# A change to a kernel

A Trainium2 kernel in Tile for eight cores. Each change is traced through the code before it is run; then its result is given, and at the end why.

## The inputs

From the reference program:

~~~python
D_MODEL = 1024
BATCH = 1
SEQ = 2048
DEPTH = 1
CHUNK = 64
GMLP_BLOCK = 128
SB_QBLOCK = 128
MIX_WIDTH = D_MODEL
WIDTH_A = MIX_WIDTH // 2
WIDTH_B = MIX_WIDTH - WIDTH_A
HEAD_DIM = 64
HEADS_A = WIDTH_A // HEAD_DIM
HEADS_B = WIDTH_B // HEAD_DIM
IN_WIDTH = 3 * WIDTH_A + 4 * WIDTH_B
DEEPNORM_ALPHA = (2 * DEPTH) ** 0.25
DEEPNORM_BETA = (8 * DEPTH) ** -0.25
LN_EPS = 1e-5
kernel_name = "hybrid_gmlp_stickbreaking_deepnorm_adaln"
_first_inputs = setup_float32
_narrow_inputs = setup_float32
_drawn_inputs = setup_float32
def setup_float32(seed: int = 0) -> dict:
    key = jax.random.key(0)
    ks = jax.random.split(key, 12)
    f32 = jnp.float32
    x = jax.random.normal(ks[0], (BATCH, SEQ, D_MODEL), f32)
    c = jax.random.normal(ks[1], (BATCH, D_MODEL), f32)
    w_ada = jax.random.normal(ks[2], (DEPTH, D_MODEL, 3 * D_MODEL), f32) * (0.1 * D_MODEL ** -0.5)
    b_ada = jax.random.normal(ks[3], (DEPTH, 3 * D_MODEL), f32) * 0.02
    w_in = jax.random.normal(ks[4], (DEPTH, D_MODEL, IN_WIDTH), f32) * D_MODEL ** -0.5
    ln_v_g = 1.0 + 0.02 * jax.random.normal(ks[5], (DEPTH, WIDTH_A), f32)
    ln_v_b = 0.02 * jax.random.normal(ks[6], (DEPTH, WIDTH_A), f32)
    w_spatial = jax.random.normal(ks[7], (DEPTH, HEADS_A, GMLP_BLOCK, GMLP_BLOCK), f32) * GMLP_BLOCK ** -0.5
    b_spatial = 1.0 + 0.02 * jax.random.normal(ks[8], (DEPTH, HEADS_A, GMLP_BLOCK), f32)
    w_out = jax.random.normal(ks[9], (DEPTH, MIX_WIDTH, D_MODEL), f32) * (MIX_WIDTH ** -0.5 * DEEPNORM_BETA)
    ln_g = 1.0 + 0.02 * jax.random.normal(ks[10], (DEPTH, D_MODEL), f32)
    ln_b = 0.02 * jax.random.normal(ks[11], (DEPTH, D_MODEL), f32)
    return {"x": x, "c": c, "w_ada": w_ada, "b_ada": b_ada, "w_in": w_in,
            "ln_v_g": ln_v_g, "ln_v_b": ln_v_b, "w_spatial": w_spatial, "b_spatial": b_spatial,
            "w_out": w_out, "ln_g": ln_g, "ln_b": ln_b}
def setup_float32(seed=0):
    import zlib
    import numpy as np
    out = dict(_first_inputs(seed))
    spreads = {}
    factors = {'b_ada': 4.771,
     'ln_v_g': 8.0,
     'ln_v_b': 8.0,
     'b_spatial': 8.0,
     'ln_g': 2.923,
     'ln_b': 2.83}
    for name, (base, spread) in spreads.items():
        noise = np.random.default_rng([zlib.crc32(name.encode()), seed]).standard_normal(out[name].shape)
        drawn = base * np.exp(spread * noise) if base else spread * noise
        out[name] = __import__('jax').numpy.asarray(drawn.astype(out[name].dtype))
    for name, factor in factors.items():
        out[name] = (out[name] * factor).astype(out[name].dtype)
    return out
def setup_float32(seed=0):
    out = dict(_narrow_inputs(seed))
    wider = {'ln_v_g': 6.09, 'ln_v_b': 5.61, 'b_spatial': 5.46, 'ln_g': 3.28, 'ln_b': 3.29}
    for name, times in wider.items():
        mean = out[name].mean()
        out[name] = (mean + times * (out[name] - mean)).astype(out[name].dtype)
    return out
def setup_float32(seed=0):
    import zlib
    import numpy as np
    out = dict(_drawn_inputs(seed))
    spreads = {}
    factors = {}
    for name, (base, spread) in spreads.items():
        noise = np.random.default_rng([zlib.crc32(name.encode()), seed]).standard_normal(out[name].shape)
        drawn = base * np.exp(spread * noise) if base else spread * noise
        out[name] = __import__('jax').numpy.asarray(drawn.astype(out[name].dtype))
    for name, factor in factors.items():
        out[name] = (out[name] * factor).astype(out[name].dtype)
    return out
def setup_inputs():
    return {k: jnp.asarray(v).astype(jnp.bfloat16) for k, v in setup_float32(0).items()}
~~~

## The kernel

This version passes the check below.

~~~python
import concourse.bass as bass
import concourse.tile as tile
from concourse import mybir
from concourse.libnrt import PhysicalAddress
from concourse.replica_groups import get_dma_mask_from_physical, logical_to_physical_core_id
BF = mybir.dt.bfloat16
F32 = mybir.dt.float32
I32 = mybir.dt.int32
AF = mybir.ActivationFunctionType
OP = mybir.AluOpType
AX = mybir.AxisListType
ET = mybir.EngineType
CHUNKS = [(0, 512), (512, 512), (1024, 512), (1536, 256), (1792, 256)]
EXCH = [
    (0, 1024, 1, 2, None),
    (1024, 512, 2, 1, None),
    (1536, 256, 3, 1, 0),
    (1792, 256, 4, 1, 32),
]
GROUPS = [list(range(8))]
ALPHA = 2.0 ** 0.25
ALPHA_HI = 1.1875
EPS = 1e-5
def input_shard_spec():
    ax = ("core_a", "core_b", "hbm")
    return {
        "w_ada": (None, None, ax),
        "b_ada": (None, ax),
        "ln_v_g": (None, ax),
        "ln_v_b": (None, ax),
        "w_spatial": (None, ax, None, None),
        "b_spatial": (None, ax, None),
    }
def to_rank0(tc, cc, sem, dst, src, acquire=None, count=1):
    for arm in tc.SwitchCoreId([ET.Pool]):
        me = arm.logical % 8
        phys = [logical_to_physical_core_id(arm.logical - me + r, arm.node_id_4) for r in range(8)]
        masks = [get_dma_mask_from_physical(p, phys[0]) for p in phys]
        pa = PhysicalAddress.from_phys(phys[0], node_id=arm.node_id_4)
        cc.remote_dma(dst[:, me, :], src, remote_sem=sem, pid=pa.pnc, routing_id=pa.rid, dma_engine_mask=masks[me])
        if me == 0 and acquire is not None:
            cc.wait_inc(sem, count * sum(m.bit_count() for m in masks), acquire=[acquire])
def kernel(tc: tile.TileContext, ins: dict, outs: list) -> None:
    nc = tc.nc
    with (
        tc.sbuf_pool(name="const", bufs=1) as cp,
        tc.sbuf_pool(name="work", bufs=3) as wp,
        tc.psum_pool(name="ps", bufs=1) as pp,
        tc.manual_schedule(engines={ET.PE, ET.Activation, ET.DVE, ET.SP, ET.Pool}),
    ):
        body(tc, nc, ins, outs, cp, wp, pp)
def body(tc, nc, ins, outs, cp, wp, pp):
    out = outs[0]
    mm = nc.tensor.matmul
    dve = nc.vector
    act = nc.scalar
    x = ins["x"][0]
    w_in = ins["w_in"][0]
    w_out = ins["w_out"][0]
    early = tc.sbuf_pool(name="early", bufs=1)
    ep = early.__enter__()
    crow = cp.tile([8, 128], BF, name="crow")
    bada = cp.tile([3, 128], BF, name="bada")
    wada = ep.tile([128, 8, 384], BF, name="wada")
    nc.scalar.dma_start(out=crow[:], in_=ins["c"][0].rearrange("(k p) -> k p", p=128))
    nc.scalar.dma_start(out=bada[:], in_=ins["b_ada"][0].rearrange("(j p) -> j p", p=128))
    nc.sync.dma_start(out=wada[:], in_=ins["w_ada"][0].rearrange("(k p) n -> p k n", p=128))
    wt = ep.tile([128, 8, 448], BF, name="wt")
    w_in_v = w_in.rearrange("(k p) n -> p k n", p=128)
    def load_w(i, sec):
        return nc.sync.dma_start(out=wt[:, :, i * 64 : (i + 1) * 64], in_=w_in_v[:, :, bass.ds(pid * 64 + sec * 512, 64)])
    pid = nc.partition_id()
    xown = ep.tile([128, 4, 512], BF, name="xown")
    x_v = x.rearrange("(c t p) d -> p c t d", c=4, t=4)
    for c, n in ((0, 1), (1, 3)):
        nc.sync.dma_start(
            out=xown[:, c : c + n, :],
            in_=x_v[:, c : c + n, bass.ds(pid // 2, 1), bass.ds((pid % 2) * 512, 512)].rearrange("p c t d -> p (c t) d"),
        )
    load_w(0, 3)
    load_w(1, 4)
    ones = cp.tile([128, 128], BF, name="ones")
    dve.memset(ones[:], 1.0)
    ident = cp.tile([128, 128], BF, name="ident")
    nc.gpsimd.memset(ident[:], 0.0)
    nc.gpsimd.affine_select(out=ident[:], in_=ident[:], pattern=[[-1, 128]], compare_op=OP.not_equal,
                            fill=1.0, base=0, channel_multiplier=1)
    modall = cp.tile([128, 8, 3], F32, name="modall")
    xT = cp.tile([128, 4, 8, 512], BF, name="xT")
    ccx_ = tc.collective(replica_groups=GROUPS, shared_outs=[modall[:], xT[:]], sems=5)
    ccx = ccx_.__enter__()
    cs = cp.tile([128, 16, 32], BF, name="cs")
    nc.gpsimd.memset(cs[:], 1.0)
    nc.gpsimd.affine_select(out=cs[:], in_=cs[:], pattern=[[1, 16], [-1, 32]], compare_op=OP.is_gt, fill=0.0, base=0, channel_multiplier=0)
    tri = cp.tile([128, 128], BF, name="tri")
    nc.gpsimd.memset(tri[:], -1.0)
    nc.gpsimd.affine_select(out=tri[:], in_=tri[:], pattern=[[-1, 128]], compare_op=OP.is_ge,
                            fill=0.0, base=0, channel_multiplier=1)
    neg = cp.tile([128, 128], BF, name="neg")
    nc.gpsimd.memset(neg[:], 0.0)
    nc.gpsimd.affine_select(out=neg[:], in_=neg[:], pattern=[[1, 128]], compare_op=OP.is_gt,
                            fill=-1.0e30, base=0, channel_multiplier=-1)
    keep = cp.tile([128, 128], BF, name="keep")
    nc.gpsimd.memset(keep[:], 1.0)
    nc.gpsimd.affine_select(out=keep[:], in_=keep[:], pattern=[[1, 128]], compare_op=OP.is_gt,
                            fill=0.0, base=0, channel_multiplier=-1)
    kT = cp.tile([128, 2048], BF, name="kT")
    qT = cp.tile([128, 2048], BF, name="qT")
    kq2 = cp.tile([128, 2, 2048], BF, name="kq2")
    vv = cp.tile([128, 16, 64], BF, name="vv")
    mh = cp.tile([128, 16], F32, name="mh")
    dve.memset(mh[:], -0.5)
    eps16 = cp.tile([128, 1], F32, name="eps16")
    dve.memset(eps16[:], EPS / 256.0)
    warm = cp.tile([1, 1], F32, name="warm")
    dve.memset(warm[:], 0.0)
    act.activation(warm[:], warm[:], AF.Softplus)
    warmp = pp.tile([128, 512], F32, name="warmp", tag="pc", bufs=1)
    for _ in range(24):
        mm(warmp[:, 0:128], ones[:], ones[:], start=True, stop=True)
    ptc = pp.tile([128, 8], BF, name="ptc", tag="misc", bufs=1)
    nc.tensor.transpose(ptc[:], crow[:], ident[:8, :8])
    cT = cp.tile([128, 8], BF, name="cT")
    dve.tensor_copy(cT[:], ptc[:])
    pm = pp.tile([128, 3], F32, name="pm", tag="misc", bufs=1)
    modf = modall[:].rearrange("p r f -> p (r f)")
    def tr_pe(c):
        px = pp.tile([128, 4, 128], BF, name="px", tag="px", bufs=2)
        for k in range(4):
            nc.tensor.transpose(px[:, k, :], xown[:, c, k * 128 : (k + 1) * 128], ident[:])
        mine = ep.tile([128, 4, 128], BF, name=f"xmine{c}")
        return mine, dve.tensor_copy(mine[:], px[:])
    def tr_send(c, mine):
        inc = ccx.remote_dma_broadcast_einops(xT[:, c], mine[:].rearrange("p a b -> p (a b)"), remote_sem=ccx.sems[c],
                                              repeat="R p f -> S p R f")
        ccx.wait_inc(ccx.sems[c], inc, acquire=[xT[:, c]])
    def xcols(c, k):
        return xT[:, c, k // 4 : 8 : 2, (k % 4) * 128 : (k % 4) * 128 + 128]
    def xrows(t, k):
        return xT[:, t // 4, (t % 4) * 2 + k // 4, (k % 4) * 128 : (k % 4) * 128 + 128]
    modr = cp.tile([128, 3], F32, name="modr")
    for j in range(3):
        mm(pm[:, j : j + 1], bada[:], ident[:3, j : j + 1], start=True, stop=False)
        for k in range(8):
            mm(pm[:, j : j + 1], wada[:, k, j * 128 : (j + 1) * 128], cT[:, k : k + 1], start=False, stop=(k == 7))
        if j == 1:
            mine0, _ = tr_pe(0)
    dve.tensor_copy(modr[:], pm[:])
    inc = ccx.remote_dma_broadcast_einops(modall[:], modr[:], remote_sem=ccx.sems[4], repeat="R p f -> S p R f")
    ccx.wait_inc(ccx.sems[4], inc, acquire=[modall[:]])
    tr_send(0, mine0)
    for c in range(1, 4):
        mine, gate_inst = tr_pe(c)
        tr_send(c, mine)
    late_loads = [load_w(4, 0), load_w(5, 1), load_w(6, 5), load_w(2, 2), load_w(3, 6)]
    tc.add_manual_dep(late_loads[0].ins, gate_inst.ins.name,
                      mybir.DependencyInfo(mybir.DependencyClass.Sync, mybir.DependencyReason.DATA), reason="queue order")
    lnvg = cp.tile([128, 64], BF, name="lnvg")
    lnvb = cp.tile([128, 64], BF, name="lnvb")
    wsp = cp.tile([128, 128], BF, name="wsp")
    bsp = cp.tile([128, 1], BF, name="bsp")
    nc.sync.dma_start(out=lnvg[:], in_=ins["ln_v_g"][0].partition_broadcast(128))
    nc.sync.dma_start(out=lnvb[:], in_=ins["ln_v_b"][0].partition_broadcast(128))
    nc.sync.dma_start(out=wsp[:], in_=ins["w_spatial"][0, 0])
    nc.sync.dma_start(out=bsp[:], in_=ins["b_spatial"][0, 0].rearrange("(p o) -> p o", o=1))
    wo = cp.tile([128, 8, 1024], BF, name="wo")
    nc.sync.dma_start(out=wo[0:64], in_=w_out[0:512, :].rearrange("(h p) n -> p h n", p=64))
    nc.sync.dma_start(out=wo[64:128], in_=w_out[512:1024, :].rearrange("(h p) n -> p h n", p=64))
    xr = cp.tile([128, 1024], BF, name="xr")
    for e in (2, 3):
        q0, n, _, nsub, slots = EXCH[e]
        p0 = slots
        nc.sync.dma_start(out=xr[p0 : p0 + n // 8, :], in_=x[bass.ds(pid * (n // 8) + q0, n // 8), :])
    xres = {}
    for e, u in ((0, 0), (0, 1), (1, 0)):
        q0, n = EXCH[e][:2]
        t_ = xres[e, u] = cp.tile([128, 512], BF, name=f"xres{e}{u}")
        for g in range(2):
            nc.sync.dma_start(out=t_[g * 64 : (g + 1) * 64, :], in_=x[bass.ds(pid * (n // 8) + q0 + u * 64, 64), g * 512 : (g + 1) * 512])
    lns = {}
    for G in (2, 4):
        P, NW = 128 // G, 1024 // G
        for nm in ("ln_g", "ln_b"):
            dst = lns[nm, G] = cp.tile([128, NW], BF, name=f"{nm}{G}")
            for g in range(G):
                nc.sync.dma_start(out=dst[g * P : (g + 1) * P, :], in_=ins[nm][0, g * NW : (g + 1) * NW].partition_broadcast(P))
    ida = []
    pairs = {}
    def late_consts():
        nc.gpsimd.memset(kT[64:128, :], 0.0)
        for b in (64, 96):
            v = kT[b : b + 16, :].rearrange("p (t f) -> p t f", f=128)
            nc.gpsimd.affine_select(out=v, in_=v, pattern=[[-1, 16], [0, 128]], compare_op=OP.not_equal,
                                    fill=-1.0, base=0, channel_multiplier=1)
        for i, val in enumerate((ALPHA_HI, ALPHA - ALPHA_HI)):
            a = cp.tile([128, 128], BF, name=f"ida{i}")
            nc.gpsimd.tensor_scalar(a[:], ident[:], val, None, OP.mult)
            ida.append(a)
        for key, G, val in ((2, 2, 0.5), (4, 4, 0.25), (0, 4, 1.0 / 1024)):
            pr = pairs[key] = cp.tile([128, 128], F32, name=f"pair{key}")
            nc.gpsimd.memset(pr[:], 0.0)
            for g in range(1 - G, G):
                nc.gpsimd.affine_select(out=pr[:], in_=pr[:], pattern=[[-1, 128]], compare_op=OP.not_equal,
                                        fill=val, base=g * (128 // G), channel_multiplier=1)
    for k in range(8):
        mm(warmp[:, 0:384], ones[:], wada[:, k, :], start=True, stop=True)
    shT = cp.tile([128, 8], BF, name="shT")
    sc1 = cp.tile([128, 8], F32, name="sc1")
    dve.tensor_scalar(sc1[:], modf[:, 8:16], 1.0, None, OP.add)
    dve.tensor_copy(shT[:], modf[:, 0:8])
    ws = cp.tile([128, 8, 448], BF, name="ws")
    def scale_w(lo, hi, eng):
        for k in range(8):
            eng.tensor_scalar(ws[:, k, lo:hi], wt[:, k, lo:hi], sc1[:, k : k + 1], None, OP.mult)
    scale_w(0, 128, dve)
    colb = cp.tile([128, 2], F32, name="colb")
    def col_bias(g, f):
        pb = pp.tile([128, 1], F32, name="pb", tag="misc", bufs=1)
        for k in range(8):
            mm(pb[:], wt[:, k, g * 128 : (g + 1) * 128], shT[:, k : k + 1], start=(k == 0), stop=(k == 7))
        dve.tensor_copy(colb[:, g : g + 1], pb[:])
    zs = cp.tile([128, 2048], BF, name="zs")
    ug = cp.tile([128, 16, 128], BF, name="ug")
    fill = []
    L = {}
    def add(cost, f):
        fill.append((cost, f))
    def unit_col(c, g):
        cols = slice(c * 512, (c + 1) * 512)
        p = [None]
        def step(k):
            def f():
                if k == 0:
                    p[0] = pp.tile([128, 512], F32, name="pcol", tag="pp", bufs=2)
                mm(p[0][:], ws[:, k, g * 128 : (g + 1) * 128], xcols(c, k), start=(k == 0), stop=(k == 7))
                if k == 7:
                    L["col", g, c] = True
                    if g == 0:
                        dve.tensor_scalar(qT[0:64, cols], p[0][0:64, :], colb[0:64, 0:1], 0.125, OP.add, OP.mult)
                        if c < 2:
                            act.activation(kT[0:64, cols], p[0][64:128, :], AF.Identity, bias=colb[64:128, 0:1])
                        else:
                            dve.tensor_scalar(kT[0:64, cols], p[0][64:128, :], colb[64:128, 0:1], None, OP.add)
                        dve.tensor_copy(kq2[64:128, 1, cols], qT[0:64, cols])
                        dve.tensor_copy(kq2[64:128, 0, cols], kT[0:64, cols])
                    else:
                        dve.tensor_scalar(zs[:, cols], p[0][:], colb[:, 1:2], 0.5, OP.add, OP.mult)
            return f
        for k in range(8):
            add(512, step(k))
    rowb = cp.tile([128, 192], F32, name="rowb")
    def unit_row(t):
        p = [None]
        def step(j, k):
            def f():
                if j == 0 and k == 0:
                    p[0] = pp.tile([128, 2, 192], F32, name="prow", tag="pp", bufs=2)
                mm(p[0][:, j, :], xrows(t + j, k), ws[:, k, 256:448], start=(k == 0), stop=(k == 7))
                if k == 7:
                    if j == 1:
                        rb = rowb[:].unsqueeze(1)
                        dve.tensor_tensor(ug[:, t : t + 2, :], p[0][:, :, 0:128], rb[:, :, 0:128].to_broadcast([128, 2, 128]), OP.add)
                        dve.tensor_tensor(vv[:, t : t + 2, :], p[0][:, :, 128:192], rb[:, :, 128:192].to_broadcast([128, 2, 64]), OP.add)
            return f
        for j in range(2):
            for k in range(8):
                add(192, step(j, k))
    shB = ep.tile([128, 8, 128], BF, name="shB")
    def bias_rows():
        pbr = pp.tile([128, 192], F32, name="pbr", tag="pc", bufs=1)
        for k in range(8):
            mm(pbr[:], shB[:, k, :], wt[:, k, 256:448], start=(k == 0), stop=(k == 7))
        dve.tensor_copy(rowb[:], pbr[:])
    def bias_z():
        col_bias(1, None)
    lp = [None]
    def gate_diag():
        dg = L["dg"] = ep.tile([128, 8, 128], BF, name="dg")
        for j in range(8):
            dve.tensor_scalar(dg[:, j, :], ident[:], modf[:, 16 + j : 17 + j], None, OP.mult)
    gb = L["gb"] = cp.tile([128, 1024], BF, name="gb")
    def gate_rows(n):
        pg = pp.tile([128, 512], F32, name="pg", tag="misc", bufs=1)
        mm(pg[:], ones[:], L["dg"][:, n * 4 : n * 4 + 4, :], start=True, stop=True)
        dve.tensor_scalar(gb[:, n * 512 : (n + 1) * 512], pg[:], 1.0, None, OP.add)
    def late_loads2():
        early.__exit__(None, None, None)
        late = tc.sbuf_pool(name="late", bufs=1, reuse_waits="tile")
        lp[0] = late.__enter__()
        L["pool"] = late
        pass
    def scale_wo(i):
        h, s = i // 2, slice((i % 2) * 512, (i % 2) * 512 + 512)
        (nc.gpsimd if i % 4 == 3 else dve).tensor_tensor(wo[:, h, s], wo[:, h, s], L["gb"][:, s], OP.mult)
    mixT = cp.tile([128, 2048], BF, name="mixT")
    def gmlp_a():
        l = lp[0]
        act.activation(ug[:, :, 64:128], ug[:, :, 64:128], AF.Gelu_apprx_tanh)
        act.activation(ug[:, :, 0:64], ug[:, :, 0:64], AF.Gelu_apprx_tanh)
    def gmlp_stats():
        l = lp[0]
        va = ug[:, :, 64:128]
        st = l.tile([128, 2, 16], F32, name="st")
        sqf = l.tile([128, 16, 64], F32, name="sqf")
        dve.tensor_reduce(st[:, 0, :], va, AX.X, OP.add)
        dve.tensor_tensor(sqf[:], va, va, OP.mult)
        dve.tensor_reduce(st[:, 1, :], sqf[:], AX.X, OP.add)
        stall = l.tile([128, 8, 32], F32, name="stall")
        with tc.collective(replica_groups=GROUPS, shared_outs=[stall[:]], sems=1) as cc:
            inc = cc.remote_dma_broadcast_einops(stall[:], st[:].rearrange("p a b -> p (a b)"), remote_sem=cc.sems[0],
                                                 repeat="R p f -> S p R f")
            cc.wait_inc(cc.sems[0], inc, acquire=[stall[:]])
        nc.gpsimd.memset(wsp[0:64, 64:128], 0.0)
        for G in (2, 4):
            nc.gpsimd.tensor_scalar(lns["ln_g", G][:], lns["ln_g", G][:], 1.0 / 16.0, None, OP.mult)
        bspf = l.tile([128, 1], F32, name="bspf")
        nc.gpsimd.tensor_copy(bspf[:], bsp[:])
        L["bspf"] = bspf
        L["wspT"] = l.tile([128, 128], BF, name="wspT")
        L["pgate"] = l.tile([128, 16, 64], BF, name="pgate")
        L["stall"] = stall
    def gmlp_b():
        l = lp[0]
        stall = L["stall"]
        va = ug[:, :, 64:128]
        gp = nc.gpsimd
        h4 = l.tile([128, 4, 32], F32, name="h4")
        h2 = l.tile([128, 2, 32], F32, name="h2")
        tot = l.tile([128, 32], F32, name="tot")
        gp.tensor_tensor(h4[:], stall[:, 0:4, :], stall[:, 4:8, :], OP.add)
        gp.tensor_tensor(h2[:], h4[:, 0:2, :], h4[:, 2:4, :], OP.add)
        gp.tensor_tensor(tot[:], h2[:, 0, :], h2[:, 1, :], OP.add)
        gp.tensor_scalar(tot[:], tot[:], 1.0 / 512.0, None, OP.mult)
        mu = tot[:, 0:16]
        var = l.tile([128, 16], F32, name="var")
        rstd = l.tile([128, 16], F32, name="rstd")
        gp.tensor_tensor(var[:], mu, mu, OP.mult)
        gp.tensor_tensor(var[:], tot[:, 16:32], var[:], OP.subtract)
        gp.tensor_scalar(var[:], var[:], 0.0, EPS, OP.max, OP.add)
        gp.tensor_tensor(rstd[:], var[:], mh[:], OP.pow)
        L["vst"] = (mu, rstd)
        L["vh"] = l.tile([128, 16, 64], F32, name="vh")
        L["vhb"] = l.tile([128, 16, 64], BF, name="vhb")
    def gmlp_v(step):
        vh, vhb = L["vh"], L["vhb"]
        mu, rstd = L["vst"]
        B3 = [128, 16, 64]
        if step == 0:
            dve.tensor_tensor(vh[:], ug[:, :, 64:128], mu.unsqueeze(2).to_broadcast(B3), OP.subtract)
        elif step == 1:
            dve.tensor_tensor(vhb[:], vh[:], rstd[:].unsqueeze(2).to_broadcast(B3), OP.mult)
        elif step == 2:
            dve.tensor_tensor(vhb[:], vhb[:], lnvg[:].unsqueeze(1).to_broadcast(B3), OP.mult)
        else:
            dve.tensor_tensor(vhb[:], vhb[:], lnvb[:].unsqueeze(1).to_broadcast(B3), OP.add)
    def gmlp_w():
        pw = pp.tile([128, 128], BF, name="pw", tag="px", bufs=2)
        nc.tensor.transpose(pw[:], wsp[:], ident[:])
        dve.tensor_copy(L["wspT"][:], pw[:])
    def gmlp_mix(h):
        pg_ = L["pgate"]
        pmx = pp.tile([128, 8, 64], F32, name="pmx", tag="px", bufs=2)
        mm(pmx[:], L["wspT"][:], L["vhb"][:, h * 8 : (h + 1) * 8, :], start=True, stop=True)
        dve.scalar_tensor_tensor(pg_[:, h * 8 : (h + 1) * 8, :], pmx[:], L["bspf"][:], ug[:, h * 8 : (h + 1) * 8, 0:64],
                                 OP.add, OP.mult)
    def gmlp_t(h):
        pg_ = L["pgate"]
        pt = pp.tile([64, 8, 128], BF, name="pt", tag="px", bufs=2)
        for j in range(8):
            nc.tensor.transpose(pt[:, j, :], pg_[:, h * 8 + j, :], ident[:])
        cols = slice(h * 1024, (h + 1) * 1024)
        dve.tensor_tensor(mixT[0:64, cols], pt[:].rearrange("p a b -> p (a b)"), zs[0:64, cols], OP.mult)
    def silu(c):
        cols = slice(c * 512, (c + 1) * 512)
        th = wp.tile([128, 512], F32, name="th", bufs=4)
        act.activation(th[:], zs[:, cols], AF.Tanh)
        dve.scalar_tensor_tensor(zs[:, cols], th[:], 1.0, zs[:, cols], OP.add, OP.mult)
    col_bias(0, None)
    unit_col(0, 0)
    for _, f in fill:
        f()
    fill.clear()
    gate_diag()
    add(0, lambda: ccx_.__exit__(None, None, None))
    unit_col(1, 0)
    add(0, lambda: dve.tensor_copy(shB[:], shT[:].unsqueeze(2).to_broadcast([128, 8, 128])))
    unit_col(2, 0)
    add(0, lambda: scale_w(256, 448, dve))
    unit_col(3, 0)
    add(1536, bias_rows)
    unit_row(0)
    unit_row(2)
    unit_row(4)
    add(0, lambda: scale_w(128, 256, nc.gpsimd))
    add(512, lambda: gate_rows(0))
    unit_row(6)
    add(512, lambda: gate_rows(1))
    add(0, late_consts)
    unit_row(8)
    add(0, bias_z)
    for t in range(10, 16, 2):
        unit_row(t)
    add(0, late_loads2)
    add(-5000, gmlp_a)
    unit_col(0, 1)
    add(0, gmlp_stats)
    for c in (1, 2):
        unit_col(c, 1)
    add(0, gmlp_b)
    unit_col(3, 1)
    total = sum(c for c, _ in fill)
    sps = {}
    pcs = {}
    def colsum_mm(batch):
        for c, t in batch:
            d = max(0, t - 4 * c)
            if t == 4 * c:
                pcs[c] = pp.tile([128, 128], F32, name="pc", tag=("pc", "misc")[c % 2], bufs=1)
            for g in range(d, 4):
                mm(pcs[c][32 * g : 32 * g + 32, :], cs[:, t, :], sps[c, t][:, (g - d) * 128 : (g - d + 1) * 128], start=(t == 4 * c),
                   stop=(t == (g if c == 0 else 4 * c - 1)))
    def colsum_out(c):
        if True:
            pc = pcs[c]
            hi = wp.tile([128, 128], BF, name="hi", bufs=2)
            lo = wp.tile([128, 128], BF, name="lo", bufs=2)
            dve.tensor_copy(hi[:], pc[:])
            dve.tensor_tensor(lo[:], pc[:], hi[:], OP.subtract)
            for g in range(4):
                cols = slice(c * 512 + g * 128, c * 512 + g * 128 + 128)
                dve.tensor_copy(qT[64:96, cols], hi[32 * g : 32 * g + 32, :])
                dve.tensor_copy(qT[96:128, cols], lo[32 * g : 32 * g + 32, :])
    def order(c):
        return [*range(4 * c, 4 * c + 4), *range(0, 4 * c)]
    batches = [[(c, t) for t in order(c)[b : b + 4]] for c in range(4) for b in range(0, 4 * c + 4, 4)]
    done = 0.0
    nwo = 0
    for i, batch in enumerate(batches):
        c = batch[0][0]
        if batch[0][1] == 4 * c:
            slack = 1500
            while ("col", 0, c) not in L or slack > 0:
                slack -= 0 if ("col", 0, c) not in L else fill[0][0]
                cost, f = fill.pop(0)
                f()
                done += cost
        pzs = []
        for j, (c, t) in enumerate(batch):
            off = max(0, t - 4 * c) * 128
            pz = pp.tile([128, 512], F32, name="pzA", tag=("px", "pz")[j % 2], bufs=2)
            if j % 2 == 0:
                kk, qq = kT[0:64, :], qT[0:64, :]
            else:
                kk, qq = kq2[64:128, 0, :], kq2[64:128, 1, :]
            mm(pz[:, off:], kk[:, t * 128 : (t + 1) * 128], qq[:, c * 512 + off : (c + 1) * 512], start=True, stop=True)
            pzs.append(pz)
        for (c, t), pz in zip(batch, pzs):
            off = max(0, t - 4 * c) * 128
            sp = cp.tile([128, 512 - off], BF, name=f"sp_{c}_{t}")
            sps[c, t] = sp
            act.activation(sp[:], pz[:, off:], AF.Softplus)
            if t >= 4 * c:
                dve.tensor_tensor(sp[:, 0:128], sp[:, 0:128], keep[:], OP.mult)
        for b in {1: (0,), 3: (1, 2), 5: (3, 4), 7: (5, 6), 9: (7, 8)}.get(i, ()):
            colsum_mm(batches[b])
        for b in {1: (0,), 3: (2,), 7: (5,)}.get(i, ()):
            colsum_out(batches[b][0][0])
        goal = total * (i + 1) / len(batches)
        while fill and done < goal:
            cost, f = fill.pop(0)
            f()
            done += cost
        if i >= 5:
            for _ in range(3):
                if nwo < 16:
                    scale_wo(nwo)
                    nwo += 1
    for _, f in fill:
        f()
    while nwo < 16:
        scale_wo(nwo)
        nwo += 1
    gmlp_w()
    colsum_mm(batches[-1])
    colsum_out(3)
    recvs, ys, ydst = [], [], []
    base = 0
    xTf = xT[:].rearrange("p a b c -> p (a b c)")
    for e, ex in enumerate(EXCH):
        recvs.append(lp[0].tile([128, 8, ex[1] // 8], BF, name=f"recv{e}"))
    for e, ex in enumerate(EXCH):
        NW = ex[1]
        ys.append(lp[0].tile([128, NW], BF, name=f"y{e}"))
        ydst.append(xTf[:, base : base + 8 * NW].rearrange("p (r n) -> p r n", r=8))
        base += 8 * NW
    cc_ = tc.collective(replica_groups=GROUPS, shared_outs=[*(r[:] for r in recvs), *ydst], sems=2 * len(EXCH))
    cc = cc_.__enter__()
    def a2a(e):
        q0, n = EXCH[e][:2]
        src = mixT[:, q0 : q0 + n].rearrange("p (s f) -> p s f", s=8)
        inc = cc.remote_dma_broadcast_einops(recvs[e][:], src, remote_sem=cc.sems[e], rearrange="R p S f -> S p R f")
        cc.wait_inc(cc.sems[e], inc, acquire=[recvs[e][:]])
    def av(k, t, w, off):
        q0, n = CHUNKS[k]
        h = n // 2
        last = t == order_k(k)[-1]
        if t * 128 == q0:
            L["po", k] = pp.tile([128, 256], F32, name="po", tag=("pc", "misc")[k % 2], bufs=1)
        po = L["po", k]
        for g in range(2):
            o = max(off - g * h, 0)
            if o < h:
                mm(po[64 * g : 64 * g + 64, o:h], vv[:, t, :], w[:, g * h + o : g * h + h], start=(t * 128 == q0),
                   stop=(t == 1 + 2 * g if k == 0 else last))
        if last:
            c0, c1 = slice(q0, q0 + h), slice(q0 + h, q0 + n)
            dve.tensor_copy(mixT[64:128, c0], po[0:64, 0:h])
            dve.tensor_tensor(mixT[64:128, c1], po[64:128, 0:h], zs[64:128, c1], OP.mult)
            L["evac", k] = dve.tensor_tensor(mixT[64:128, c0], mixT[64:128, c0], zs[64:128, c0], OP.mult)
            for e, ex in enumerate(EXCH):
                if ex[2] == k and e > 0:
                    a2a(e)
    pys = {}
    def dims(e):
        sb = EXCH[e][1] // 8 // EXCH[e][3]
        G = 128 // sb
        return sb, G, 1024 // G
    def residual(e, u=0):
        sb, G, NW = dims(e)
        p0 = EXCH[e][4]
        py = pys[e, u] = pp.tile([128, 512], F32, name="py", tag="px", bufs=2)
        for i in range(2):
            for g in range(G):
                mm(py[g * sb : (g + 1) * sb, 0:NW], ida[i][0:64, p0 : p0 + sb], xr[0:64, g * NW : (g + 1) * NW], start=(i == 0), stop=False)
    def outproj(e, u=0):
        sb, G, NW = dims(e)
        l = lp[0]
        if e < 2:
            pys[e, u] = pp.tile([128, 512], F32, name="py", tag="px", bufs=2)
        py = pys[e, u]
        for h in range(8):
            for g in range(G):
                mm(py[g * sb : (g + 1) * sb, 0:NW], recvs[e][:, h, u * sb : (u + 1) * sb], wo[:, h, g * NW : (g + 1) * NW],
                   start=(e < 2 and h == 0), stop=(h == 7))
        mv = L["mv", e, u] = l.tile([128, 2], F32, name=f"mv{e}{u}")
        if e == 3:
            sq = l.tile([128, NW], F32, name="sq")
            act.activation(sq[:], py[:, 0:NW], AF.Square, accum_out=mv[:, 1:2])
            dve.tensor_reduce(mv[:, 0:1], py[:, 0:NW], AX.X, OP.add)
            return
        if e < 2:
            py = l.tile([128, 512], F32, name=f"res{e}{u}")
            dve.scalar_tensor_tensor(py[:], xres[e, u][:], ALPHA, pys[e, u][:], OP.mult, OP.add)
            pys[e, u] = py
        bst = l.tile([128, 6], F32, name=f"bst{e}{u}")
        dve.bn_stats(bst[:], py[:, 0:NW])
        dve.bn_aggr(mv, bst[:])
        dve.scalar_tensor_tensor(mv[:, 1:2], mv[:, 0:1], mv[:, 0:1], mv[:, 1:2], OP.mult, OP.add)
    def norm(e, u=0):
        sb, G, NW = dims(e)
        l = lp[0]
        nm = f"{e}{u}"
        ps = pp.tile([128, 2], F32, name="pst", tag="pz", bufs=2)
        mm(ps[:], pairs[G if e < 3 else 0][:], L["mv", e, u][:], start=True, stop=True)
        me = l.tile([128, 2], F32, name=f"me{nm}")
        dve.tensor_copy(me[:], ps[:])
        t1 = l.tile([128, NW], F32, name=f"t1{nm}")
        v = l.tile([128, 1], F32, name=f"v{nm}")
        mu, ex2 = me[:, 0:1], me[:, 1:2]
        y = ys[e][:, u * NW : (u + 1) * NW]
        if e >= 2:
            dve.scalar_tensor_tensor(v[:], mu, mu, ex2, OP.mult, OP.subtract)
            dve.tensor_scalar(v[:], v[:], -1.0, 0.0, OP.mult, OP.max)
            act.activation(v[:], v[:], AF.Sqrt, bias=eps16[:], scale=1.0 / 256.0)
            dve.scalar_tensor_tensor(t1[:], pys[e, u][:, 0:NW], mu, lns["ln_g", G][:], OP.subtract, OP.mult)
            dve.reciprocal(v[:], v[:])
            dve.scalar_tensor_tensor(y, t1[:], v[:], lns["ln_b", G][:], OP.mult, OP.add)
            return
        gp = nc.gpsimd
        rs = l.tile([128, 1], F32, name=f"rs{nm}")
        gp.tensor_tensor(v[:], mu, mu, OP.mult)
        gp.tensor_tensor(v[:], ex2, v[:], OP.subtract)
        gp.tensor_scalar(v[:], v[:], 0.0, EPS, OP.max, OP.add)
        gp.tensor_scalar(v[:], v[:], 1.0 / 256.0, None, OP.mult)
        gp.tensor_tensor(rs[:], v[:], mh[:, 0:1], OP.pow)
        dve.scalar_tensor_tensor(t1[:], pys[e, u][:, 0:NW], mu, lns["ln_g", G][:], OP.subtract, OP.mult)
        dve.scalar_tensor_tensor(y, t1[:], rs[:], lns["ln_b", G][:], OP.mult, OP.add)
    def send(e, u=0):
        sb, G, NW = dims(e)
        U = EXCH[e][3]
        to_rank0(tc, cc, cc.sems[len(EXCH) + e], ydst[e][:, :, u * NW : (u + 1) * NW], ys[e][:, u * NW : (u + 1) * NW],
                 ydst[e] if u == U - 1 else None, U)
    def store(e, after=None):
        q0, n, _, nsub, _ = EXCH[e]
        sb, G, NW = dims(e)
        rows = out[0, q0 : q0 + n, :].rearrange("(r u p) n -> u p r n", r=8, u=nsub)
        with tc.If(pid == 0):
            for u in range(nsub):
                for g in range(G):
                    st = nc.sync.dma_start(out=rows[u, :, :, g * NW : (g + 1) * NW],
                                           in_=ydst[e][g * sb : (g + 1) * sb, :, u * NW : (u + 1) * NW])
                    if after is not None:
                        tc.add_manual_dep(st.ins, after.ins.name, mybir.DependencyInfo(mybir.DependencyClass.Sync,
                                          mybir.DependencyReason.DATA), reason="queue order")
                        after = None
    def order_k(k):
        q0, n = CHUNKS[k]
        d = q0 // 128
        return [*range(d, d + n // 128), *range(0, d)]
    bl = [(k, t) for k in range(len(CHUNKS)) for t in order_k(k)]
    events = {0: [lambda: silu(0), lambda: gmlp_v(0)], 2: [lambda: gmlp_v(1)],
              3: [lambda: silu(1), lambda: gmlp_v(2)], 4: [lambda: gmlp_v(3)],
              14: [lambda: gmlp_mix(0)], 15: [lambda: gmlp_mix(1), lambda: silu(2)],
              16: [lambda: gmlp_t(0), lambda: a2a(0), lambda: silu(3)], 17: [lambda: gmlp_t(1)],
              18: [lambda: outproj(0, 0)], 20: [lambda: outproj(0, 1)],
              22: [lambda: norm(0, 0), lambda: send(0, 0)], 24: [lambda: norm(0, 1), lambda: send(0, 1)],
              42: [lambda: store(0, L["evac", 3])],
              43: [lambda: outproj(1)], 49: [lambda: norm(1), lambda: send(1)],
              51: [lambda: residual(2), lambda: outproj(2), lambda: residual(3)]}
    avs = {3: 0, 7: 4, 10: 7, 14: 11, 18: 15, 22: 19, 26: 23, 33: 30, 40: 37, 47: 44, 51: 48, 53: 53}
    pend = []
    for i, (k, t) in enumerate(bl):
        q0, n = CHUNKS[k]
        c, cc0 = q0 // 512, q0 % 512
        off = max(0, t * 128 - q0)
        offc = max(0, t - 4 * c) * 128
        diag = t * 128 >= q0
        pz = pp.tile([128, 512], F32, name="pzB", tag=("pz", "pp")[i % 2], bufs=2)
        mm(pz[:, off:n], kT[:, t * 128 : (t + 1) * 128], qT[:, q0 + off : q0 + n], start=True, stop=False)
        mm(pz[:, off:n], tri[:], sps[c, t][:, cc0 + off - offc : cc0 + n - offc], start=False, stop=not diag)
        if diag:
            mm(pz[:, off : off + 128], ident[:], neg[:], start=False, stop=True)
        w = wp.tile([128, 512], BF, name="w", bufs=12)
        act.activation(w[:, off:n], pz[:, off:n], AF.Exp)
        pend.append((k, t, w, off))
        if i == len(bl) - 1:
            act.activation(warm[:], warm[:], AF.Sqrt)
        while i in avs and len(pend) > i - avs[i]:
            av(*pend.pop(0))
        for e in events.get(i, ()):
            e()
    norm(2)
    send(2)
    store(1, L["evac", 4])
    store(2)
    outproj(3)
    norm(3)
    send(3)
    store(3)
    cc_.__exit__(None, None, None)
    L["pool"].__exit__(None, None, None)
~~~

## The check

Each version is built for the chip and then run in the instruction-level simulator with its race detector on. The run must end, and the outputs must be finite and agree with the reference within bounds. A version can fail by a data race, a semaphore race, a deadlock, NaN or inf, wrong values, a read of memory that it has not written, or a refusal by the build. The simulator fills memory that was never written with NaN and refuses most reads of bytes that still belong to an earlier tile. Tile gives a tile its slot at its first write; tiles of one tag take their slots in the order in which the code first writes them, while other ready work may be reordered; a deadlock over slots is found when the kernel is built. The race detector takes semaphore waits and drains, with what follows from them, as order. Queue order serves between TensorE's matmuls and transposes, except in the row-tile case below; on another engine it does not order a compute instruction's write after an earlier compute instruction's read, whatever the distance. It also counts as data races, when nothing orders them, two engines on one PSUM bank and 32-partition quadrant, reads included; two matmuls from different row tiles of one tiling mode into one bank and quadrant; and two Pool instructions in which different Q7 cores both read or both write the same 16 partitions, the cores being counted from each operand's start partition. A wait on an engine's compute instruction covers its earlier compute instructions. Most reads of SBUF or PSUM bytes last written under another tensor's name are refused, padding included.

## Change 1, to the kernel above

~~~diff
--- before.py
+++ after.py
@@ -186,7 +186,12 @@
                 nc.sync.dma_start(out=dst[g * P : (g + 1) * P, :], in_=ins[nm][0, g * NW : (g + 1) * NW].partition_broadcast(P))
     ida = []
     pairs = {}
+    bspf = cp.tile([128, 1], F32, name="bspf")
     def late_consts():
+        nc.gpsimd.memset(wsp[0:64, 64:128], 0.0)
+        nc.gpsimd.tensor_copy(bspf[:], bsp[:])
+        for G in (2, 4):
+            nc.gpsimd.tensor_scalar(lns["ln_g", G][:], lns["ln_g", G][:], 1.0 / 16.0, None, OP.mult)
         nc.gpsimd.memset(kT[64:128, :], 0.0)
         for b in (64, 96):
             v = kT[b : b + 16, :].rearrange("p (t f) -> p t f", f=128)
@@ -291,7 +296,7 @@
         pass
     def scale_wo(i):
         h, s = i // 2, slice((i % 2) * 512, (i % 2) * 512 + 512)
-        (nc.gpsimd if i % 4 == 3 else dve).tensor_tensor(wo[:, h, s], wo[:, h, s], L["gb"][:, s], OP.mult)
+        (nc.gpsimd if i in (1, 4) else dve).tensor_tensor(wo[:, h, s], wo[:, h, s], L["gb"][:, s], OP.mult)
     mixT = cp.tile([128, 2048], BF, name="mixT")
     def gmlp_a():
         l = lp[0]
@@ -310,12 +315,6 @@
             inc = cc.remote_dma_broadcast_einops(stall[:], st[:].rearrange("p a b -> p (a b)"), remote_sem=cc.sems[0],
                                                  repeat="R p f -> S p R f")
             cc.wait_inc(cc.sems[0], inc, acquire=[stall[:]])
-        nc.gpsimd.memset(wsp[0:64, 64:128], 0.0)
-        for G in (2, 4):
-            nc.gpsimd.tensor_scalar(lns["ln_g", G][:], lns["ln_g", G][:], 1.0 / 16.0, None, OP.mult)
-        bspf = l.tile([128, 1], F32, name="bspf")
-        nc.gpsimd.tensor_copy(bspf[:], bsp[:])
-        L["bspf"] = bspf
         L["wspT"] = l.tile([128, 128], BF, name="wspT")
         L["pgate"] = l.tile([128, 16, 64], BF, name="pgate")
         L["stall"] = stall
@@ -333,13 +332,13 @@
         gp.tensor_scalar(tot[:], tot[:], 1.0 / 512.0, None, OP.mult)
         mu = tot[:, 0:16]
         var = l.tile([128, 16], F32, name="var")
-        rstd = l.tile([128, 16], F32, name="rstd")
+        rstd = l.tile([128, 16], BF, name="rstd")
         gp.tensor_tensor(var[:], mu, mu, OP.mult)
         gp.tensor_tensor(var[:], tot[:, 16:32], var[:], OP.subtract)
         gp.tensor_scalar(var[:], var[:], 0.0, EPS, OP.max, OP.add)
         gp.tensor_tensor(rstd[:], var[:], mh[:], OP.pow)
         L["vst"] = (mu, rstd)
-        L["vh"] = l.tile([128, 16, 64], F32, name="vh")
+        L["vh"] = l.tile([128, 16, 64], BF, name="vh")
         L["vhb"] = l.tile([128, 16, 64], BF, name="vhb")
     def gmlp_v(step):
         vh, vhb = L["vh"], L["vhb"]
@@ -361,7 +360,7 @@
         pg_ = L["pgate"]
         pmx = pp.tile([128, 8, 64], F32, name="pmx", tag="px", bufs=2)
         mm(pmx[:], L["wspT"][:], L["vhb"][:, h * 8 : (h + 1) * 8, :], start=True, stop=True)
-        dve.scalar_tensor_tensor(pg_[:, h * 8 : (h + 1) * 8, :], pmx[:], L["bspf"][:], ug[:, h * 8 : (h + 1) * 8, 0:64],
+        dve.scalar_tensor_tensor(pg_[:, h * 8 : (h + 1) * 8, :], pmx[:], bspf[:], ug[:, h * 8 : (h + 1) * 8, 0:64],
                                  OP.add, OP.mult)
     def gmlp_t(h):
         pg_ = L["pgate"]
@@ -374,7 +373,10 @@
         cols = slice(c * 512, (c + 1) * 512)
         th = wp.tile([128, 512], F32, name="th", bufs=4)
         act.activation(th[:], zs[:, cols], AF.Tanh)
-        dve.scalar_tensor_tensor(zs[:, cols], th[:], 1.0, zs[:, cols], OP.add, OP.mult)
+        if c == 0:
+            dve.scalar_tensor_tensor(zs[:, cols], th[:], 1.0, zs[:, cols], OP.add, OP.mult)
+        else:
+            nc.gpsimd.scalar_tensor_tensor(zs[:, cols], th[:], 1.0, zs[:, cols], OP.add, OP.mult)
     col_bias(0, None)
     unit_col(0, 0)
     for _, f in fill:
@@ -608,14 +610,14 @@
         d = q0 // 128
         return [*range(d, d + n // 128), *range(0, d)]
     bl = [(k, t) for k in range(len(CHUNKS)) for t in order_k(k)]
-    events = {0: [lambda: silu(0), lambda: gmlp_v(0)], 2: [lambda: gmlp_v(1)],
-              3: [lambda: silu(1), lambda: gmlp_v(2)], 4: [lambda: gmlp_v(3)],
-              14: [lambda: gmlp_mix(0)], 15: [lambda: gmlp_mix(1), lambda: silu(2)],
-              16: [lambda: gmlp_t(0), lambda: a2a(0), lambda: silu(3)], 17: [lambda: gmlp_t(1)],
-              18: [lambda: outproj(0, 0)], 20: [lambda: outproj(0, 1)],
-              22: [lambda: norm(0, 0), lambda: send(0, 0)], 24: [lambda: norm(0, 1), lambda: send(0, 1)],
+    events = {0: [lambda: silu(0), lambda: gmlp_v(0)], 1: [lambda: silu(1)], 2: [lambda: gmlp_v(1)],
+              3: [lambda: gmlp_v(2)], 4: [lambda: gmlp_v(3)], 5: [lambda: silu(2)], 6: [lambda: silu(3)],
+              14: [lambda: gmlp_mix(0)], 15: [lambda: gmlp_mix(1)],
+              16: [lambda: gmlp_t(0), lambda: a2a(0)], 17: [lambda: gmlp_t(1)],
+              18: [lambda: outproj(0, 0), lambda: outproj(0, 1), lambda: norm(0, 0), lambda: send(0, 0)],
+              21: [lambda: norm(0, 1), lambda: send(0, 1)],
               42: [lambda: store(0, L["evac", 3])],
-              43: [lambda: outproj(1)], 49: [lambda: norm(1), lambda: send(1)],
+              43: [lambda: outproj(1)], 47: [lambda: norm(1), lambda: send(1)],
               51: [lambda: residual(2), lambda: outproj(2), lambda: residual(3)]}
     avs = {3: 0, 7: 4, 10: 7, 14: 11, 18: 15, 22: 19, 26: 23, 33: 30, 40: 37, 47: 44, 51: 48, 53: 53}
     pend = []
~~~

### Trace

1. The hunks in order.
 - `bspf` becomes a `cp` tile. `late_consts` gains a Pool memset of `wsp[0:64, 64:128]`, the `bsp` to `bspf` copy and the two 1/16 scalings of `lns["ln_g", G]`.
 - `scale_wo` uses Pool for i in (1, 4) instead of 3, 7, 11, 15.
 - `gmlp_stats` loses those four Pool operations.
 - `rstd` and `vh` become BF.
 - `gmlp_mix` reads `bspf` directly.
 - `silu(1..3)` runs its combine on Pool.
 - `events`: silu moves to 1, 5 and 6; `outproj(0,1)`, `norm(0,0)` and `send(0,0)` move to 18, `norm/send(0,1)` to 21, `norm/send(1)` to 47 (tags px and pz, Pool sends).

2. Do the moved constants find their bytes written? `wsp`, `bsp` and both `lns` are filled by `nc.sync.dma_start` lines that stand before `def late_consts`. `add(0, late_consts)` runs later, so Tile sees DMA write, then Pool access. The function runs once, so the 1/16 factor is applied once, which matches `scale=1.0/256.0` on the variance. Readers come later: `gmlp_w` transposes `wsp` after the fill is drained, `gmlp_mix` reads `bspf` at event 14, `norm` reads `ln_g` from 18. `bspf` is bound before `late_consts` is called, and no other `bspf` tile remains. `lns` is also bound before the call. Closed.

3. Can Pool hang on those DMAs? The SP queue holds loads; the only manual dependency there is `late_loads[0]` after `gate_inst`, a DVE copy of a PE transpose made before any of this. No SP load waits on `late_consts`. The collective `ccx_` is left before it, by `add(0, lambda: ccx_.__exit__...)` ahead of `unit_col(1, 0)`'s successor steps. No cycle.

4. Q7 core ownership. The new operands `wsp[0:64]`, `bspf[:]`, `bsp[:]`, `lns[...][:]`, `th[:]`, `zs[:, cols]` and `wo[:, h, s]` all start at partition 0, so core k touches 16k..16k+15 in every one. The neighbours with shifted starts are `kT[64:128]` and `kT[b:b+16]`. There different cores do write one group (core 4 for `bspf[:]` and core 0 for `kT[64:128]`, on partitions 64 to 79), as they already do for `kT` and `ida` in the passing kernel.

5. `scale_wo` on i = 1 and 4. i=1 is h=0, s=512:1024; i=4 is h=2, s=0:512. The first calls come at batch 5 (0, 1, 2), then 3, 4, 5 at batch 6. Could Pool read `gb` before it is written? The index-to-batch mapping is unchanged; only the engine differs. The fill cost shows the order: each `unit_col` counts 4096, each `unit_row` 3072. Total is 4·4096 + 8·3072 + 4·4096 + 1536 + 1024 − 5000, less `unit_col(0,0)` already drained = 49,000 or so. `gate_rows(1)` is reached after 3·4096 + 1536 + 4·3072 + 1024 = 27,136, and the goal at batch 5 is 6/10 of the total, about 29,500. Since the two numbers are near, an exact sum is due: 12,288 + 1,536 + 24,576 + 1,024 − 5,000 + 16,384 = 50,808; 0.6 of it is 30,485. `gate_rows(1)` is done before `scale_wo(1)`. Pool's `wo` slice then precedes the outproj matmuls, which Tile makes wait. Closed.

6. BF `rstd` and `vh`. Pool writes `rstd` by `OP.pow` from F32 operands; DVE reads `rstd[:].unsqueeze(2)` as a BF broadcast. Neither is a reduction, so no accumulation check applies. Numerically each rounding is at most 2^-9 relative. `vhb` was already BF after each of three steps, so two more roundings of like size are added. The row-correlated `rstd` error is at most about 0.2%, on one half of the mix, before a LayerNorm. F seems unlikely, though the bound is not printed.

7. `nc.gpsimd.scalar_tensor_tensor` with F32 `th`, immediate 1.0, BF `zs` in place. All operands are in SBUF, so the no-PSUM rule of the Trainium skill's GPSIMD page is kept. Whether the builder accepts this method on Pool: the Trainium skill does not say; the kernel already uses `tensor_tensor` and `tensor_scalar` there. This stays as a residual risk of H.

8. Order of `zs`. ACT reads `zs[:, cols]` for Tanh and Pool then waits for it through `th`. Readers: `av` for k=1 finishes at i=14 (`14: 11`), after silu(1) at event 1; k=2 at 26, after silu(2) at 5; `gmlp_t(1)` at 17, after silu(2) and silu(3). All are later in code and Tile orders them by semaphore. `th` has `bufs=4` and four silus, so no slot is reused. Pool holds `gmlp_b` before silu(1), and silu(3) before `a2a(0)` at 16; none waits on something behind it.

9. Event 18. `outproj(0,0)` and `outproj(0,1)` take the two px slots left by `pt(0)` and `pt(1)`, both consumed by the DVE products of events 16 and 17. DVE order is chain (0,0), chain (0,1), then `norm`. PE order is matmuls (0,0), (0,1), then pst, which needs `mv00`, already queued on DVE. No cycle. `recvs[0]` arrives from `a2a(0)` at 16, and its sources are complete: k=1 ends at bl index 11, popped at i=14.

10. Slots of tag pz: i=16 A, i=18 B, pst00 A, i=20 B, pst01 (event 21) A, i=22 B. Each prior tile's reader (Exp on ACT, or the `me` copy) is issued earlier in code. Event 47: i=46, pst, i=48, the same pattern. With distinct banks, waits on release order the engines.

11. Sends. `send(0,0)` then `send(0,1)` share a semaphore with the wait at u=1, `count` 2, as its order requires. Both precede `a2a(1)`, triggered at i=26. `send(1)` at 47 follows `a2a(2)` from i=40 and precedes `a2a(3)` from the end. `store(1)` stays after the loop. The counts do not change.

12. Space: `cp` gains a padded small tile; the late pool loses that tile and 2048 bytes of `vh`. Small, skipped.

13. No fault is established. The riskiest new access is the Pool write of `zs` in `silu(1..3)`, closed by the ordering through `th` and by its readers at 14, 17 and 26. What remains is Pool acceptance of that instruction and the BF rounding. The forecast is a pass.

Verdict before the run: it passes the check (chance of passing: 77 in 100).

### Result

The version was refused by the build.

~~~text
ValueError: I-1156: Engine Pool is invalid for TensorScalarPtr instruction. Must be DVE. A scalar_tensor_tensor runs only on the Vector engine (DVE), and the compiler refuses the program. Use nc.vector.scalar_tensor_tensor
~~~

## Trying a fix

Step 7 left this acceptance as an open risk, and the refusal settles it: I-1156 says that `scalar_tensor_tensor`, named there as TensorScalarPtr, must run on DVE. The line that sets it off is the new `else` branch of `silu`, `nc.gpsimd.scalar_tensor_tensor(zs[:, cols], th[:], 1.0, ...)`, reached for c = 1, 2 and 3, first by `silu(1)` at event 1. Every other printed `scalar_tensor_tensor` is a `dve` call. A repair has to form `(th + 1) * zs` on Pool from instructions that it takes. The kernel already gives Pool `tensor_scalar` and `tensor_tensor`, so an in-place add of 1.0 to `th` followed by the product does it. Returning these three to DVE would also build, but would undo the intended move.

~~~diff
--- before.py
+++ after.py
@@ -377,5 +377,6 @@
             dve.scalar_tensor_tensor(zs[:, cols], th[:], 1.0, zs[:, cols], OP.add, OP.mult)
         else:
-            nc.gpsimd.scalar_tensor_tensor(zs[:, cols], th[:], 1.0, zs[:, cols], OP.add, OP.mult)
+            nc.gpsimd.tensor_scalar(th[:], th[:], 1.0, None, OP.add)
+            nc.gpsimd.tensor_tensor(zs[:, cols], th[:], zs[:, cols], OP.mult)
     col_bias(0, None)
     unit_col(0, 0)
~~~

Both replacement calls are forms that the kernel already runs on Pool, so I-1156 should be gone. `th` stays F32 and private to its silu, all operands start at partition 0, and Tile orders the add, the product and the later readers of `zs`. No tile or count is added. The remaining risks are the F32 by BF input pair on Pool, the BF rounding of `rstd` and `vh`, and a fault in the moved events that the refusal hid; each looks small. Chance of passing: 85 in 100.

The patched version passed the check.

The run confirms that Pool takes the two calls, with one F32 and one BF input, and that no second fault shows in the simulator; the patched version was not run on a chip. The patch cures the fault. It gives up only the fused form, two Pool instructions for one, and keeps the move. No other printed line needs mending. "Returning these three to DVE would also build" was not run.

## Why change 1 failed

The deciding rule comes from the message: the build accepts a `scalar_tensor_tensor` on the Vector engine alone. No shape, dtype or ordering enters into it. In the passing kernel before the change, every `scalar_tensor_tensor` was called on `dve`, the one in `silu` included, and that protected these lines.

On a chip. The build refuses this version, so no program exists and nothing reaches a chip.

The trace in hindsight. Step 7 is where the forecast failed. It found the instruction, asked whether the builder accepts this method on Pool, and left that as "a residual risk of H". It leaned on `tensor_tensor` and `tensor_scalar` already running on Pool, but those are other instructions. Step 13 then named the Pool write of `zs` as the riskiest access, took it as closed by ordering, and forecast a pass with the legality of that same instruction still open.

The printed code gave a hint, not a proof: Pool arithmetic in `gmlp_b` and `norm` is spelled out in `tensor_tensor` and `tensor_scalar` steps.

Step 3 is only loose about the `ccx_.__exit__` entry: it stands before all of `unit_col(1, 0)`, and so before `late_consts` as the step needs. Step 3 is also wrong that the only manual dependency on the SP queue is that of `late_loads[0]`: `store(0, L["evac", 3])` and `store(1, L["evac", 4])` add one each to a `nc.sync` store. Those stores stand in the code after `late_consts` and after the loads it reads, so its conclusion holds. Step 6 understates the rounding: bf16 keeps eight significant bits, so one rounding is up to about 2^-8 relative, or 0.4%, not 2^-9 and 0.2%. The patched version keeps `rstd` and `vh` in BF and passed, so the larger figure did no harm in this check.

Step 8 omits some readers of `zs`: the last `av` of k=0 at i=7, of k=3 at i=40 and of k=4 at i=53, and `gmlp_t(0)` at 16. The silu calls that each needs precede it, so nothing changes. The fill sums of step 5, 27,136, 50,808 and about 30,485, recount correctly; its first estimates, 49,000 and 29,500, are low, and the step itself replaces them.

To carry over. When a change moves an instruction to another engine, check that exact instruction's legality there; a neighbour such as `tensor_tensor` running on Pool says nothing about `scalar_tensor_tensor`, which the build accepts only on the Vector engine.
